# A change to a kernel

A Trainium2 kernel in raw Bass. Each change is traced through the code before it is run; then its result is given, and at the end why.

## The inputs

From the reference program:

~~~python
D_MODEL = 1024
BATCH = 1
SEQ = 512
DEPTH = 1
D_MIX = D_MODEL
HEAD_DIM = 64
GDN_HEADS = (D_MIX // 2) // HEAD_DIM
GDN_WIDTH = GDN_HEADS * HEAD_DIM
CONV_K = 4
CHUNK = 64
SWA_Q_HEADS = (D_MIX // 2) // HEAD_DIM
SWA_KV_HEADS = 2
SWA_GROUP = SWA_Q_HEADS // SWA_KV_HEADS
SWA_Q_WIDTH = SWA_Q_HEADS * HEAD_DIM
SWA_KV_WIDTH = SWA_KV_HEADS * HEAD_DIM
WINDOW = 128
BLOCK = 128
ROPE_THETA = 10000.0
N_GROUPS = 4
EXPERTS_PER_GROUP = 8
N_EXPERTS = N_GROUPS * EXPERTS_PER_GROUP
TOP_K = 2
D_EXPERT = D_MODEL // 4
EPS = 1e-6
IN_WIDTHS = (GDN_WIDTH, GDN_WIDTH, GDN_WIDTH, GDN_WIDTH, GDN_HEADS, GDN_HEADS,
             SWA_Q_WIDTH, SWA_KV_WIDTH, SWA_KV_WIDTH)
IN_WIDTH = sum(IN_WIDTHS)
MIX_OUT_WIDTH = GDN_WIDTH + SWA_Q_WIDTH
HEAD_DIM_2 = 128
HEADS_PER_GROUP = 4
DILATED_GROUPS = ((128, 1), (512, 4), (2048, 16))
N_GROUPS_2 = 3
N_ATTN_HEADS = N_GROUPS_2 * HEADS_PER_GROUP
ATTN_QKV_WIDTH = N_ATTN_HEADS * HEAD_DIM_2
BAND_BLOCK = 128
LRU_WIDTH = D_MODEL
def setup_inputs(seed=0):
    out = dict(first_inputs(seed))
    for name, value in second_inputs(seed + 1).items():
        if name != "x":
            out[name + "_2"] = value
    return out
def setup_inputs(seed=0):
    import zlib
    import numpy as np
    out = dict(_drawn_inputs(seed))
    spreads = {}
    factors = {'q_norm': 5.17,
     'k_norm': 5.405,
     'sinks': 63.76,
     'b_group': 22.529,
     'b_router': 7.832,
     'lru_b_x_2': 8.0,
     'lru_b_a_2': 8.0,
     'ffn2_norm_post_2': 3.785}
    for name, (base, spread) in spreads.items():
        noise = np.random.default_rng([zlib.crc32(name.encode()), seed]).standard_normal(out[name].shape)
        drawn = base * np.exp(spread * noise) if base else spread * noise
        out[name] = __import__('jax').numpy.asarray(drawn.astype(out[name].dtype))
    for name, factor in factors.items():
        out[name] = (out[name] * factor).astype(out[name].dtype)
    return out
~~~

## The kernel

This version passes the check below. Parts that the changes do not touch are left out, as marked.

~~~python
from contextlib import ExitStack
import numpy as np
import concourse.bass as bass
from concourse import mybir
F32 = mybir.dt.float32
F32R = mybir.dt.float32r
I32 = mybir.dt.int32
U32 = mybir.dt.uint32
BF16 = mybir.dt.bfloat16
ALU = mybir.AluOpType
ACT = mybir.ActivationFunctionType
AX_X = mybir.AxisListType.X
P = 128
T = 512
D = 1024
NT = T // P
KD = D // P
HD = 64
H = 8
# ... lines 20 to 22 left out
QKV = 1536
# ... lines 24 to 26 left out
NFF = FF // P
# ... lines 28 to 31 left out
RING = 6
SLOT = 2048
# ... lines 34 to 39 left out
def constants():
# ... lines 41 to 43 left out
    parts = {
# ... lines 45 to 61 left out
    half = HD // 2
# ... lines 63 to 92 left out
def build(nc, a, const_dram, out):
    ctx = ExitStack()
    with ctx:
        memory = ctx.enter_context(ExitStack())
        def sb(name, shape, dt=F32):
            tensors.append((name, shape))
            return memory.enter_context(nc.sbuf_tensor(name, shape, dt))
# ... lines 100 to 102 left out
        SUCCESSOR = {
# ... lines 104 to 118 left out
            "m_sigmoids": ("g_roots", 1), "l_mixed": ("g_diff", v), "l_rec": ("g_decay", v),
            "rec_high": ("w_squares", 1),
# ... lines 121 to 132 stand in the diff
            "out_stored": ("ada_loaded6", 16), "tables_loaded": ("ada_loaded7", 16), "g_exps": ("ada1_ps", 1),
        }
        def before(name):
            return SUCCESSOR[name][1] if name in SUCCESSOR else 0
        def S(name):
            if name in SUCCESSOR:
                return S(SUCCESSOR[name][0])
            if name not in sems:
                sems[name] = ctx.enter_context(nc.semaphore(name))
            return sems[name]
        tally = {}
        def nxt(e, name, by=1):
            key = (str(e.engine), name)
            tally[key] = tally.get(key, before(name)) + by
            e.wait_ge(S(name), tally[key])
# ... lines 148 to 158 left out
        ring = sb("ring", [P, RING, SLOT])
        X = sb("residual", [P, NT, D])
        hT = sb("hT", [P, KD, T])
# ... lines 162 to 171 left out
        HID = NFF * T
        GDN_SLOT = 1
        HI_AT = 24672
        split = {}
        typed = ctx.enter_context(ExitStack())
        for name, shape in tensors[:-1] + [("hid_high", [P, HID]), ("hid_low", [P, HID]), ("between", [P, HI_AT - 2 * HID]),
                                           ("hT_high", [P, KD * T])]:
            split[name] = typed.enter_context(nc.sbuf_tensor(name + "_split", shape, F32R))
        typed.close()
        for name, shape in tensors[:-1] + [("low_end", [P, 8192]), ("expert_out", [P, 8192]), ("small_end", [P, 2616]),
                                           ("places", [P, 4096]), ("h2_low", [P, 4096])]:
            view = ctx.enter_context(nc.sbuf_tensor(name + "_moe", shape, F32R))
            split.setdefault(name, view)
        bank = [ctx.enter_context(nc.psum_tensor(f"bank{i}", [P, 512], F32)) for i in range(8)]
        def region(at, width, pattern=None, base=None, **kw):
            r = (A if base is None else base)[:, at:at + width]
            return r.rearrange(pattern, **kw) if pattern else r
# ... lines 189 to 198 left out
        SLOTS = []
        FIRST = {}
# ... lines 201 to 203 left out
        def t_slots(w, c0, c1):
            return [w[:, n:n + 256].rearrange("(k p) n -> p k n", p=P) for n in range(c0, c1, 256)]
        def n_slots(w, c0, c1):
            return [w[r:r + 512, n:n + 512].rearrange("(k p) n -> p k n", p=P)
                    for n in range(c0, c1, 512) for r in (0, 512)]
# ... lines 209 to 211 left out
        plan("sq", n_slots(w_in, 2064, 2064 + 512))
        plan("skv", t_slots(w_in, 2576, 2832))
        plan("qkv", t_slots(w_in, 0, QKV))
# ... lines 215 to 217 left out
        MOE_AT = len(SLOTS)
# ... lines 219 to 223 left out
        for g in range(3):
            for i, name in enumerate("qkv"):
# ... lines 226 to 231 left out
        plan("gl1", t_slots(w_in2, 7680, 8704))
        plan("yr", t_slots(w_in2, 5632, 6656))
# ... lines 234 to 246 stand in the diff
                sp.dma_start(view, src).then_inc(loaded[i % RING], 16)
        def need(pe, i):
            pe.wait_ge(loaded[i % RING], 16 * (i // RING + 1))
# ... lines 250 to 254 left out
        wab = region(28752, KD * 16, "p (k n) -> p k n", n=16)
# ... lines 256 to 266 left out
        def sp_small(sp):
            sp.dma_start(K[:, 0:n_first], const_dram[:, 0:n_first]).then_inc(S("ident_loaded"), 16)
            at = 0
            for name, n in VEC1:
                sp.dma_start(vec1[at:at + n, :], chunked(a[name], n)).then_inc(S("vectors_loaded"), 16)
                at += n
        def sp_ada1(sp, first, count):
            for i in range(first, first + count):
                sp.dma_start(ada_w[:, i], w_ada[:, 256 * i:256 * i + 256].rearrange("(k p) n -> p k n", p=P))\
                  .then_inc(S(f"ada_loaded{i}"), 16)
        def sp_const(sp):
            sp.dma_start(K[:, n_first:n_keep], const_dram[:, n_first:n_keep]).then_inc(S("const_loaded"), 16)
        def sp_x(sp):
            for t in range(NT):
                sp.dma_start(X[:, t, :], a["x"][0, t * P:(t + 1) * P, :]).then_inc(S("x_loaded"), 16)
        def act_small(act):
            at, _ = WHERE["bucket0"]
            act.dma_start(buckets[0:33, :], const_dram[0:33, at:at + 1536]).then_inc(S("buckets_loaded"), 16)
            act.dma_start(btab[0:32, :], a["rel_bias_table_2"]).then_inc(S("buckets_loaded"), 16)
# ... lines 286 to 289 left out
        def act_rows(act):
# ... lines 291 to 293 left out
            act.dma_start(wab, w_in[:, 2048:2064].rearrange("(k p) n -> p k n", p=P)).then_inc(S("wab_loaded"), 16)
# ... lines 295 to 329 left out
        def dve_ada1(dve, slots):
            for i in slots:
# ... lines 332 to 339 left out
                mm.then_inc(S("ada_sums"), 1)
        def dve_mod(dve, m0, m1, sums):
# ... lines 342 to 347 left out
            dve.drain().then_inc(S("mod_ready"), 1)
        def pe_ada2(pe, u):
            pe_ada2_turn(pe, u - 1)
            if u % 2 == 0:
# ... lines 352 to 357 left out
                mm.then_inc(S("ada_ps"), 1)
        def act_ada2(act, u):
            if u % 2 == 0:
                nxt(act, "ada_ps")
                act.activation(ada_row[0:1, :], bank[7][0:1, 0:256], ACT.Copy).then_inc(S("ada_taken"), 1)
        def pe_ada2_turn(pe, u):
# ... lines 364 to 369 left out
            for j in range(2):
                c = slice(P * j, P * j + P)
                left, right = (ada_row[0:1, c], one[0:1, :]) if u % 2 == 0 else (ada_sum[:, u // 2 % 2, c], one)
                mm = pe.matmul(bank[7][:, 256 + 2 * u + j:257 + 2 * u + j], left, right, start=True, stop=True)
            if u % 2 == 1:
                mm.then_inc(S("slots_used"), 2)
            if u == 15:
                pe.drain().then_inc(S("ada_turned"), 1)
        def dve_ada2_part(dve, u):
            i = u // 2
            s = FIRST["ada2"] + 2 * i + 1
            w = slot_view(s, 256)
            acc = ada_sum[:, i % 2, :]
            if u % 2 == 0:
                dve.wait_ge(loaded[s % RING], 16 * (s // RING + 1))
                if i >= 2:
                    dve.wait_ge(S("slots_used"), FIRST["ada2"] + 2 * i - 2)
# ... lines 387 to 390 left out
            if u % 2 == 1:
                mm.then_inc(S("ada_acc"), 1)
# ... lines 393 to 424 stand in the diff
                for k in range(KD - 1):
                    mm = pe.transpose(bank[k][:, t * P:(t + 1) * P], xn1[:, t, k * P:(k + 1) * P], ident)
                    if t == NT - 1:
                        mm.then_inc(S("x_turned"), 1)
        def pe_turn1_last(pe):
            nxt(pe, "mod_ready")
            for t in range(NT):
                mm = pe.transpose(bank[KD - 1][:, t * P:(t + 1) * P], xn1[:, t, (KD - 1) * P:KD * P], ident)
            mm.then_inc(S("x_turned"), 1)
        def pe_hT(pe):
            nxt(pe, "hT_even")
            nxt(pe, "hT_odd")
        convT = region(0, QKV // P * T, "p (m t) -> p m t", t=T)
        qkv = region(6144, NT * QKV, "p (t n) -> p t n", n=QKV)
# ... lines 439 to 441 left out
        ab = region(20480, 64, "p (t n) -> p t n", n=16)
        sq = region(20544, 2048, "p (t n) -> p t n", n=512)
        skv = region(22592, 1024, "p (t n) -> p t n", n=256)
        convin = region(23616, 1040, "p (b t) -> p b t", b=2)
        xn1 = region(24656, 4096, "p (t n) -> p t n", n=D)
# ... lines 447 to 502 stand in the diff
            pe_gdn_sums(pe)
# ... lines 504 to 512 stand in the diff
            act.activation(squares_q, sq, ACT.Square)
            act.activation(squares_k, sk3, ACT.Square).then_inc(S("w_squares"), 1)
            for m in range(NM):
                i, j = m // 2, m % 2
                if j == 0:
                    nxt(act, "qkvT_ps")
                else:
                    act.wait_ge(S("slots_used"), FIRST["qkv"] + i + 1)
# ... lines 521 to 526 stand in the diff
                    nxt(act, "w_ss")
                    act.activation(w_r, w_ss, ACT.Sqrt, bias=eps, scale=1.0 / HD).then_inc(S("w_roots"), 1)
                if m == 3:
# ... lines 530 to 532 left out
                if m == 4:
                    nxt(act, "g_abs")
                    act.activation(g_e, g_s, ACT.Exp, scale=-1.0).then_inc(S("g_exp"), 1)
            for m in (NM - 2, NM - 1):
# ... lines 537 to 551 left out
                                             convacc[:, j, :], ALU.mult, ALU.add)
            i.then_inc(S("conv_done"), 1)
        def dve_proj1(dve):
# ... lines 555 to 566 stand in the diff
            for m in range(NM):
                dve_conv1(dve, m)
                if m == 0:
                    dve_swa_sums(dve)
                if m == 1:
                    dve_gdn_abs(dve)
                if m == 2:
                    nxt(dve, "w_roots")
# ... lines 575 to 586 stand in the diff
                i = dve.tensor_copy(z[:, t, :], bank[2 + t][:, :])
            i.then_inc(S("z_taken"), 1)
        def pe_qkv(pe):
            nxt(pe, "silu_done", NM)
            for t in range(NT):
                for g in range(3):
                    b = bank[(3 * t + g) % 2]
                    if 3 * t + g >= 2:
                        nxt(pe, "qkv_taken")
# ... lines 596 to 598 left out
        def act_qkv(act):
            for t in range(NT):
                for g in range(3):
                    nxt(act, "qkv_turned")
                    act.activation(qkv[:, t, 512 * g:512 * g + 512], bank[(3 * t + g) % 2][:, :], ACT.Copy)\
                       .then_inc(S("qkv_taken"), 1)
        small = region(28880, 1216)
        NW = H + 2
# ... lines 607 to 616 left out
        w_r = sm(48, 40, "p (t h) -> p t h", t=NT)
        w_mx, w_nmx, w_den, w_es = (sm(88 + 32 * i, 32) for i in range(4))
        sq4 = sq.rearrange("p t (h e) -> p t h e", e=HD)
# ... lines 620 to 627 stand in the diff
        Pw = region(23616, 1024, "p (b i k) -> p b i k", b=2, i=2)
        PwT = region(24656, 1024, "p (b i k) -> p b i k", b=2, i=2)
        TWO_PI = 2 * np.pi
# ... lines 631 to 635 left out
        def sp_positions(sp):
            sp.dma_start(pos_i, a["positions"][0].rearrange("(t p) -> p t", p=P),
                         allow_slow_non_contiguous=True).then_inc(S("positions_loaded"), 16)
        def dve_swa_sums(dve):
            nxt(dve, "w_squares")
            dve.tensor_reduce(w_ss[:, :, 0:H], squares_q.rearrange("p t (h e) -> p t h e", e=HD), AX_X, ALU.add)
            dve.tensor_reduce(w_ss[:, :, H:NW], squares_k.rearrange("p t (h e) -> p t h e", e=HD), AX_X, ALU.add)\
               .then_inc(S("w_ss"), 1)
        def dve_angles(dve):
            nxt(dve, "positions_loaded", 16)
# ... lines 646 to 653 left out
            dve.tensor_scalar(turns, turns, ROUND, None, ALU.subtract)
# ... lines 655 to 659 left out
            dve.drain()
            dve.scalar_tensor_tensor(turns, ang, -1.0, ang, ALU.mult, ALU.min)
# ... lines 662 to 672 stand in the diff
                k4 = sk3[:, t, :].rearrange("p (h e) -> p h e", e=HD)
# ... lines 674 to 679 stand in the diff
                shape = [P, heads, half]
# ... lines 681 to 688 stand in the diff
                dve.tensor_tensor(u[3], x2, c, ALU.mult)
                dve.drain()
                if heads == H:
                    dve.tensor_tensor(x1, u[0], u[1], ALU.subtract)
                    dve.tensor_tensor(x2, u[2], u[3], ALU.add)
                else:
                    for i in range(2):
                        dve.tensor_tensor(kk[:, t, :, i, 0:half], u[0], u[1], ALU.subtract)
                        dve.tensor_tensor(kk[:, t, :, i, half:HD], u[2], u[3], ALU.add)
                if t >= 1:
                    dve.drain()
        def pe_swa_turn(pe):
            nxt(pe, "w_qk")
            nxt(pe, "z_taken")
            for j in range(NPAIR):
                for t in range(NT):
                    pe.transpose(bank[j][:, t * P:(t + 1) * P], sq[:, t, j * P:(j + 1) * P], ident)
# ... lines 706 to 889 left out
        def dve_gdn_prep(dve):
# ... lines 891 to 903 left out
            scaled(dve, kn, kn, g_ss[:, :, H:2 * H]).then_inc(S("g_normed"), 1)
# ... lines 905 to 908 left out
            dve.drain().then_inc(S("g_scaled"), 1)
        def pool_gdn_prep(pool):
# ... lines 911 to 921 left out
            pool.drain().then_inc(S("g_parts"), 1)
        def act_gdn_prep(act):
            act.drain()
            act.activation(squares, qkv[:, :, 0:1024], ACT.Square).then_inc(S("g_squares"), 1)
# ... lines 926 to 935 left out
            act.activation(g_r, g_ss, ACT.Sqrt, bias=eps).then_inc(S("g_roots"), 1)
# ... lines 937 to 1050 left out
        def act_wo(act, i):
            act.wait_ge(loaded[wo_at(i)], 16 * ((FIRST["w_out"] + i) // RING + 1))
            for kk_ in range(2):
                mm = act.activation(wo_hi[i][:, kk_, :], slot_view(FIRST["w_out"] + i, D)[:, kk_, :], ACT.Copy)
            mm.then_inc(S("wo_high"), 1)
        def pool_wo(pool, i, q):
# ... lines 1057 to 1061 left out
            if q == 3:
                mm.then_inc(S("wo_low"), 1)
# ... lines 1064 to 1069 left out
        def pe_gdn_turned(pe, t, b):
# ... lines 1071 to 1073 left out
            mm.then_inc(S("o_turned"), 1)
        def pe_end_step(pe, s):
            if s == LAST:
                for k in range(4):
# ... lines 1078 to 1080 left out
                    mm.then_inc(S("swa_turned"), 1)
# ... lines 1082 to 1101 left out
        def pe_w_out(pe):
# ... lines 1103 to 1110 left out
            for t in range(NT):
                for half in range(2):
# ... lines 1113 to 1116 left out
                    if t < NT - 1 or half == 0:
                        mm.then_inc(S("out1_half"), 1)
                    else:
                        mm.then_inc(S("slots_used"), 4)
# ... lines 1121 to 1128 left out
        def pe_xn2(pe, t):
            for half in range(2):
# ... lines 1131 to 1134 left out
                mm.then_inc(S("x_turned"), 1)
# ... lines 1136 to 1144 left out
        def act_gdn_turned(act, t, b):
            nxt(act, "o_turned")
            act.activation(gdnT_hi[:, :, t * P:(t + 1) * P], bank[b][:, :].rearrange("p (k n) -> p k n", n=P), ACT.Copy)\
               .then_inc(S("o_high"), 1)
        def dve_gdn_turned(dve, t, b):
            nxt(dve, "o_high")
            c = slice(t * P, (t + 1) * P)
            dve.tensor_tensor(gdnT_lo[:, :, c], bank[b][:, :].rearrange("p (k n) -> p k n", n=P),
                              gdnT_hi[:, :, c].bitcast(F32), ALU.subtract).then_inc(S("o_low"), 1)
# ... lines 1154 to 1164 left out
        def act_end_step(act, s):
# ... lines 1166 to 1171 left out
            if s == LAST + 1:
                for k in range(4):
                    nxt(act, "swa_turned")
                    act.activation(swaT_hi[:, k, :], bank[SWA_BANKS[k]][:, :], ACT.Copy).then_inc(S("swa_high"), 1)
# ... lines 1176 to 1202 left out
        def dve_end_step(dve, s):
# ... lines 1204 to 1209 left out
            if s == LAST + 1:
                dve.wait_ge(S("g_Ml"), XAT[N_UNIT - 1, 4])
                dve_gate(dve, diag1, 16)
                for k in range(4):
                    nxt(dve, "swa_high")
                    dve.tensor_tensor(swaT_lo[:, k, :], bank[SWA_BANKS[k]][:, :], swaT_hi[:, k, :].bitcast(F32),
                                      ALU.subtract).then_inc(S("swa_low"), 1)
# ... lines 1217 to 1480 left out
        def act_h2T(act, t, scale, shift):
            nxt(act, "x_turned")
            for k in range(4):
                i = act.activation(hT[:, k, t * P:(t + 1) * P], bank[2 * t][:, k * P:(k + 1) * P], ACT.Identity,
                                   bias=shift[:, k:k + 1], scale=scale[:, k:k + 1])
# ... lines 1486 to 2083 left out
        def three(pe, dst, left, right, start, stop):
            for n, (l, r) in enumerate(((0, 0), (0, 1), (1, 0))):
                mm = pe.matmul(dst, left[l], right[r], start=start and n == 0, stop=stop and n == 2)
            return mm
        def pe_ffn(pe, tag):
            f = FIRST[tag]
            def parts(n, cols):
# ... lines 2091 to 2138 left out
                        mm.then_inc(S("tile_done"), 1)
# ... lines 2140 to 2194 left out
        def act_rows_in(act, post_name, pre_name, after=None):
# ... lines 2196 to 2200 left out
        def turned_of(t, half, at=(0, 2, 4, 6)):
# ... lines 2202 to 2207 left out
                    nxt(act, "tile_done")
# ... lines 2209 to 2370 left out
        def mix_raw(pe, n):
            pe.wait_ge(S(f"mix_raw{n % 3}"), 16 * (n // 3 + 1) + before(f"mix_raw{n % 3}"))
            cols = SLOTS[MIX + n].shape[-1]
            return raw(n)[:, 0:SLOTS[MIX + n].shape[1] * cols].rearrange("p (k n) -> p k n", n=cols)
        def pe_split_t(pe, dst, w, j, hi, lo, ready=None):
# ... lines 2376 to 2383 left out
        def pe_half(pe, n, j, w, hi, lo, ready=None):
            if n:
                nxt(pe, f"d_taken{j}")
            pe_split_t(pe, bank[j], w, j, hi, lo, ready).then_inc(S("d_ps0" if j == 0 else "slots_used"), 1)
        def half_ready(e, n, j):
            if j == 0:
                e.wait_ge(S("d_ps0"), SPLIT.index(n) + 1 + before("d_ps0"))
            else:
                e.wait_ge(S("slots_used"), MIX + n + 1)
# ... lines 2393 to 2501 left out
        def act_mix(act):
            mix_high(act, 1)
            act_coefficients(act)
            for n in range(GL0):
                mix_high(act, n + 2)
                for j in range(2):
                    if n < XR:
                        if j == 0:
                            if n == XR - 2:
                                for i in range(4):
                                    act.wait_ge(S(f"rec_stored{i}"), 16 + before(f"rec_stored{i}"))
# ... lines 2513 to 2516 left out
                    else:
                        m = 2 * (n - XR) + j
                        half_ready(act, n, j)
                        if m >= 2:
                            act.wait_ge(S("l_conv"), m - 1 + before("l_conv"))
                        act.activation(l_in[:, j, 3:3 + T], bank[j][:, :], ACT.Copy).then_inc(S(f"d_taken{j}"), 1)
# ... lines 2523 to 2538 left out
            for n in range(YR, REC_W):
                mix_high(act, n + 2)
                for j in range(2):
# ... lines 2542 to 2546 left out
                    act.activation(rec_hi[:, m, :], l_r(m), ACT.Copy).then_inc(S("rec_high"), 1)
            for n in range(4):
# ... lines 2549 to 2552 left out
                i.then_inc(S("m_high"), 1)
# ... lines 2554 to 2563 left out
        def dve_scores(dve, u):
# ... lines 2565 to 2575 left out
            if g == 2:
                dve.wait_ge(S(f"rec_stored{i}"), 16 + before(f"rec_stored{i}"))
# ... lines 2578 to 2595 left out
        def dve_conv(dve, m):
            j = m % 2
            if j == 0:
                dve.wait_ge(S("d_taken0"), SPLIT.index(XR + m // 2) + 1 + before("d_taken0"))
            else:
                dve.wait_ge(S("d_taken1"), SPLIT.index(XR + m // 2) + 1 + before("d_taken1"))
# ... lines 2602 to 2608 left out
        def dve_mix(dve):
            for n in range(GL0):
                for j in range(2):
# ... lines 2612 to 2614 left out
                    if n < XR and j == 1:
                        if n == XR - 2:
                            for i in range(4):
                                dve.wait_ge(S(f"rec_stored{i}"), 16 + before(f"rec_stored{i}"))
# ... lines 2619 to 2639 left out
            dve.wait_ge(S("mix_high"), SPLIT.index(n) + 1 + before("mix_high"))
            dve.tensor_tensor(low(n), raw(n), high(n).bitcast(F32), ALU.subtract).then_inc(S("last_low"), 1)
        def dve_merged(dve, n):
# ... lines 2643 to 2645 left out
            i.then_inc(S("m_low"), 1)
        def pool_mix(pool):
            for n in range(N_MIX):
                if n in SPLIT and n < N_MIX - 1:
                    mix_low(pool, n)
                for step in (2 * n - 4, 2 * n - 3):
# ... lines 2652 to 2655 left out
                    pool.wait_ge(S("d_o_taken"), u + 1 + before("d_o_taken"))
                    pool.wait_ge(S("d_p"), u + 1 + before("d_p"))
# ... lines 2658 to 2664 left out
                    if i == 3:
                        for b in range(4):
                            pool.wait_ge(S(f"rec_stored{b}"), (16 if g == 1 else 80) + before(f"rec_stored{b}"))
# ... lines 2668 to 2731 left out
        merged_hi.append(region(10240, T, base=split["hid_high"]))
# ... lines 2733 to 2746 left out
        def pe_lru(pe):
            nxt(pe, "attnT_ready")
            w_lru = [mix_raw(pe, LRU + which) for which in range(2)]
            pe.wait_ge(S("l_conv"), KD + before("l_conv"))
            for m in range(KD):
# ... lines 2752 to 2754 left out
                for which in range(2):
# ... lines 2756 to 2759 left out
                    if which == 0 and m == KD - 1:
                        mm.then_inc(S("slots_used"), 1)
                if m < KD - 1:
                    mm.then_inc(S("l_gate_ps"), 1)
                else:
                    mm.then_inc(S("slots_used"), 1)
        def pe_attn(pe):
            for i in range(4):
                w = mix_raw(pe, ATTN + i)
                for j in range(2):
# ... lines 2770 to 2779 left out
                    else:
                        mm.then_inc(S("slots_used"), 1)
        def act_lru(act):
            nxt(act, "l_c")
            for m in range(KD):
# ... lines 2785 to 2787 left out
                else:
                    act.wait_ge(S("slots_used"), MIX + LRU + 2)
# ... lines 2790 to 2795 left out
            for m in range(KD):
                act.activation(l_t[:, m, :], l_t[:, m, :], ACT.Tanh, scale=l_c[:, m:m + 1]).then_inc(S("l_tanh"), 1)
# ... lines 2798 to 2801 left out
        def act_coefficients(act):
            nxt(act, "l_abs")
            act.activation(l_e, l_z, ACT.Exp, scale=-1.0).then_inc(S("l_exp"), 1)
# ... lines 2805 to 2817 left out
        def dve_attn(dve, ms):
            for m in ms:
                if m % 2 == 0:
                    nxt(dve, "m_attn_ps")
                else:
                    dve.wait_ge(S("slots_used"), MIX + ATTN + m // 2 + 1)
                dve.tensor_tensor(g_a[:, m, :], g_a[:, m, :], bank[A_BANKS[m % 6]][:, :], ALU.mult)\
                   .then_inc(S("m_attn"), 1)
        def dve_lru(dve):
            for m in range(KD):
                dve.wait_ge(S("l_gates"), m + 1 + before("l_gates"))
# ... lines 2829 to 2844 left out
            for m in range(KD):
                if m % 2 == 0:
                    dve.wait_ge(S("d_taken0"), SPLIT.index(YR + m // 2) + 1 + before("d_taken0"))
                else:
                    dve.wait_ge(S("d_taken1"), SPLIT.index(YR + m // 2) + 1 + before("d_taken1"))
# ... lines 2850 to 2854 left out
        def pe_out2(pe):
# ... lines 2856 to 2858 left out
            def down(i):
                n = OUT2 + i
                if i < 3:
                    pe.wait_ge(S("mix_low"), SPLIT.index(n) + 1 + before("mix_low"))
# ... lines 2863 to 2871 left out
            for i in range(2):
# ... lines 2873 to 2877 left out
                mm.then_inc(S("slots_used"), 1)
            w = [down(i) for i in (2, 3)]
            for t in range(NT):
                for half in range(2):
# ... lines 2882 to 2884 left out
                    if t < NT - 1 or half == 0:
                        mm.then_inc(S("tile_done"), 1)
                    else:
                        mm.then_inc(S("slots_used"), 2)
                if t >= 2:
                    pe_xT(pe, t - 2)
        def sp_out(sp):
# ... lines 2892 to 2895 left out
            sp.wait_ge(S("out_stored"), 16 * NT + before("out_stored"))
        block = ctx.enter_context(nc.Block())
        def c1(i):
            return mod[:, i:i + 8]
        @block.sync
        def _(sp):
# ... lines 2902 to 2906 left out
            load(sp, 0, FIRST["ada2"])
            load(sp, FIRST["ada2"], MOE_AT - FIRST["ada2"])
# ... lines 2909 to 2918 left out
        def _(act):
            act_small(act)
            act_c(act)
# ... lines 2922 to 2930 stand in the diff
            act_swa_turn(act)
            act_swa(act)
# ... lines 2933 to 2935 left out
            nxt(act, "mod_ready")
            act_norm2(act, c1(32), c1(24))
# ... lines 2938 to 2945 left out
            act_rows_in(act, "ffn1_norm_post_2", "mix_norm_pre_2", FIRST["ffn1"] + 2 * NPAIRS)
            act_between(act, FIRST["ffn1_down"] + NPAIRS, "mix")
# ... lines 2948 to 2950 left out
            act_between(act, FIRST["w_out2"] + 4, "ffn2")
            act_ffn(act, "ffn2")
            act_rows_in(act, "ffn2_norm_post_2", None, FIRST["ffn2"] + 2 * NPAIRS)
            act_last(act, FIRST["ffn2_down"] + NPAIRS)
        @block.tensor
        def _(pe):
            pe_small(pe)
            pe_bias(pe)
            pe_ada1(pe, 0, 1)
# ... lines 2960 to 2966 stand in the diff
            pe_z(pe)
            pe_swa_turn(pe)
            pe_swa(pe)
            meet(pe)
            nxt(pe, "g_scaled")
            nxt(pe, "g_parts")
# ... lines 2973 to 2991 left out
        def _(dve):
            dve_small(dve)
            dve_bias(dve)
# ... lines 2995 to 3003 stand in the diff
            dve_z(dve)
            dve_swa_turn(dve)
# ... lines 3006 to 3008 left out
            dve_norm2(dve, c1(32), c1(24))
# ... lines 3010 to 3048 left out
~~~

## The check

Each version is built for the chip and then run in the instruction-level simulator with its race detector on. The run must end, and the outputs must be finite and agree with the reference within bounds. A version can fail by a data race, a semaphore race, a deadlock, NaN or inf, wrong values, a read of memory that it has not written, or a refusal by the build. The simulator fills memory that was never written with NaN and refuses most reads of bytes that still belong to an earlier tile. The race detector takes semaphore waits and drains, with what follows from them, as order. Queue order serves between TensorE's matmuls and transposes, except in the row-tile case below; on another engine it does not order a compute instruction's write after an earlier compute instruction's read, whatever the distance. It also counts as data races, when nothing orders them, two engines on one PSUM bank and 32-partition quadrant, reads included; two matmuls from different row tiles of one tiling mode into one bank and quadrant; and two Pool instructions in which different Q7 cores both read or both write the same 16 partitions, the cores being counted from each operand's start partition. A wait on an engine's compute instruction covers its earlier compute instructions. Most reads of SBUF or PSUM bytes last written under another tensor's name are refused, padding included.

## Change 1, to the kernel above

~~~diff
--- before.py
+++ after.py
@@ -121,12 +121,13 @@
             "rest_low": ("btab_ones", 1),
             "rest_raw1": ("sq_taken", 1), "rest_raw2": ("proj1_done", 1), "m_merged": ("g_G", 1), "ada_taken": ("conv_in", 12), "ada_acc": ("vectors_turned", 2), "w_recip": ("columns_ready", 1), "w_normed": ("cact_ready", 1),
             "h2_low": ("g_squares", 1), "w_split": ("g_ready", 1), "w_row_ps": ("g_sums", 1), "w_row": ("w_qT", 1), "iota_wide": ("ada_sums", 5),
-            "tile_done": ("x_loaded", 64), "m_high": ("r_wexp", 1), "m_low": ("r_taken", 1), "xT_high": ("g_MT", 8), "hT_low": ("g_X1", 8),
-            "swa_turned": ("buckets_loaded", 32), "swa_high": ("qkvT_ps", 6), "swa_low": ("positions_loaded", 16),
-            "wo_high": ("vectors_loaded", 80), "wo_low": ("ident_loaded", 16), "o_turned": ("wab_loaded", 16),
-            "o_high": ("qkv_taken", 12), "o_low": ("g_scaled", 1), "out1_half": ("brow_stored", 48),
+            "p1_high": ("x_loaded", 64), "tile_done": ("p1_high", 75), "m_high": ("r_wexp", 1), "m_low": ("r_taken", 1), "xT_high": ("g_MT", 8), "hT_low": ("g_X1", 8),
+            "p1_low_pool": ("buckets_loaded", 32), "swa_turned": ("p1_low_pool", 39), "swa_high": ("qkvT_ps", 6), "swa_low": ("positions_loaded", 16),
+            "h_high": ("vectors_loaded", 80), "h_low": ("ident_loaded", 16),
+            "wo_high": ("h_high", 80 + KD), "wo_low": ("h_low", 16 + KD), "o_turned": ("wab_loaded", 16),
+            "o_high": ("qkv_taken", 12), "o_low": ("g_scaled", 1), "p1_low_dve": ("brow_stored", 48), "out1_half": ("p1_low_dve", 52),
             "x1_new": ("rows_loaded", 128),
-            "g_parts": ("brow_ps", 1), "ada_ps": ("ab_ps", 1), "g_normed": ("brow_ready", 1), "skv_taken": ("const_loaded", 16),
+            "g_parts": ("brow_ps", 1), "g_normed": ("brow_ready", 1), "skv_taken": ("const_loaded", 16),
             "g_beta": ("vectors2_loaded", 128), "g_Tt": ("silu_done", 12), "g_Tm": ("qkv_turned", 12), "ada_turned": ("conv_done", 12), "ffn2_high": ("ffn1_high", 33), "ffn2_low": ("ffn1_low", 33),
             "ffn1_raw0": ("ada_loaded0", 16), "ffn1_raw1": ("ada_loaded1", 16), "ffn1_raw2": ("ada_loaded2", 16),
             "ffn2_raw0": ("ada_loaded3", 16), "ffn2_raw1": ("ada_loaded4", 16), "ffn2_raw2": ("ada_loaded5", 16),
@@ -234,13 +235,17 @@
         plan("rec", t_slots(a["w_rec_branch_2"][0], 0, D))
         plan("w_out2", d_slots(a["w_out_2"][0], D))
         ffn_slots("ffn2")
+        P1 = list(range(FIRST["sq"], FIRST["z"] + 2))
         loaded = [S(f"slot{i}_loaded") for i in range(RING)]
         def slot_view(i, n):
             return ring[:, i % RING, :].rearrange("p (k n) -> p k n", n=n)
         def load(sp, first, count):
             for i in range(first, first + count):
                 if i >= RING:
-                    sp.wait_ge(S("slots_used"), i - RING + 1)
+                    free = i - RING + 1
+                    if (i - RING) in (P1[7], P1[8]):
+                        free = P1[-1] + 1
+                    sp.wait_ge(S("slots_used"), free)
                 src = SLOTS[i]
                 n = src.shape[-1]
                 view = ring[:, i % RING, 0:src.shape[1] * n].rearrange("p (k n) -> p k n", n=n)
@@ -393,32 +398,40 @@
         def dve_ada2(dve):
             nxt(dve, "ada_turned")
             dve_mod(dve, 16, 48, bank[7][:, 256:288])
-        def act_norm(act, junk, scale, shift, mod_first=False):
+        def act_norm(act, junk):
             for t in range(NT):
                 act.activation(junk, X[:, t, :], ACT.Square, accum_out=ss[:, t:t + 1])
                 act.drain()
                 act.activation(rstd[:, t:t + 1], ss[:, t:t + 1], ACT.Sqrt, bias=eps, scale=1.0 / D)\
                    .then_inc(S("rms_ready"), 1)
-            if mod_first:
-                nxt(act, "mod_ready")
-            for k in range(0, KD, 2):
-                nxt(act, "x_turned", 2 if k else 1)
-                i = act.activation(hT[:, k, :], bank[k][:, :], ACT.Identity, bias=shift[:, k:k + 1],
+        def act_hT(act, scale, shift):
+            nxt(act, "mod_ready")
+            for k in range(KD):
+                nxt(act, "x_turned")
+                if k % 2 == 0:
+                    act.activation(hT[:, k, :], bank[k][:, :], ACT.Identity, bias=shift[:, k:k + 1],
                                    scale=scale[:, k:k + 1])
-            tally[(str(act.engine), "x_turned")] += 1
-            i.then_inc(S("hT_even"), 1)
+                    act.drain()
+                    act.activation(h_hi[:, k, :], hT[:, k, :], ACT.Copy).then_inc(S("h_high"), 1)
+                else:
+                    act.activation(h_hi[:, k, :], bank[k][:, :], ACT.Identity, bias=shift[:, k:k + 1],
+                                   scale=scale[:, k:k + 1]).then_inc(S("h_high"), 1)
         def dve_xn(dve, xn):
             for t in range(NT):
                 nxt(dve, "rms_ready")
                 dve.reciprocal(ss[:, t:t + 1], rstd[:, t:t + 1])
                 dve.drain()
                 dve.tensor_scalar(xn[:, t, :], X[:, t, :], ss[:, t:t + 1], None, ALU.mult).then_inc(S("xn_ready"), 1)
-        def dve_scale(dve, scale, shift):
-            for k in range(1, KD, 2):
-                nxt(dve, "x_turned", 2)
-                i = dve.tensor_scalar(hT[:, k, :], bank[k][:, :], scale[:, k:k + 1], shift[:, k:k + 1],
+        def dve_hT(dve, scale, shift):
+            for k in range(KD):
+                nxt(dve, "h_high")
+                if k % 2:
+                    nxt(dve, "x_turned", 2)
+                    dve.tensor_scalar(hT[:, k, :], bank[k][:, :], scale[:, k:k + 1], shift[:, k:k + 1],
                                       ALU.mult, ALU.add)
-            i.then_inc(S("hT_odd"), 1)
+                    dve.drain()
+                dve.tensor_tensor(h_lo[:, k, :], hT[:, k, :], h_hi[:, k, :].bitcast(F32), ALU.subtract)\
+                   .then_inc(S("h_low"), 1)
         def pe_turn1(pe):
             for t in range(NT):
                 nxt(pe, "xn_ready")
@@ -447,56 +460,89 @@
         junk1 = region(1024, D)
         convacc = region(24656, 1024, "p (b t) -> p b t", b=2)
         NM = QKV // P
-        def pe_gemm_t(pe, s, nk, rhs, banks, ready, free=None):
-            need(pe, s)
+        h_hi = region(16384 - HID, 4096, "p (k t) -> p k t", base=split["hid_low"], t=T)
+        h_lo = split["hT"]
+        P1_HI = [region(6144, 2048, base=split["hid_high"]), region(8192, 2048, base=split["hid_high"]),
+                 region(12288 - HID, 2048, base=split["hid_low"]), region(14336 - HID, 2048, base=split["hid_low"])]
+        skv_hi = region(0, 2176, "p (k n) -> p k n", base=split["hid_high"], n=272)
+        ab_lo = region(2176, 128, "p (k n) -> p k n", base=split["hid_high"], n=16)
+        SKV, Z = FIRST["skv"], FIRST["z"]
+        def p1_hi(s, n):
+            if s == SKV:
+                return skv_hi[:, :, 0:256]
+            if s >= Z:
+                flat_ = split["ring"][:, 1 + s - Z, :]
+            else:
+                flat_ = P1_HI[s if s < SKV else (s - 1) % 4]
+            return flat_.rearrange("p (k n) -> p k n", n=n)
+        def p1_lo(s, n):
+            return split["ring"][:, s % RING, :].rearrange("p (k n) -> p k n", n=n)
+        def act_p1(act, s):
             n = SLOTS[s].shape[-1]
-            w = ring[:, s % RING, 0:nk * n].rearrange("p (k n) -> p k n", n=n)
-            for j in range(n // P):
-                if free is not None:
-                    free(j)
-                for k in range(nk):
-                    mm = pe.matmul(banks[j][:, :], w[:, k, j * P:(j + 1) * P], rhs[:, k, :],
-                                   start=(k == 0), stop=(k == nk - 1))
-                if j < n // P - 1:
-                    mm.then_inc(S(ready), 1)
-            return mm
-        def pe_gemm_n(pe, s, lhs, banks):
+            act.wait_ge(loaded[s % RING], 16 * (s // RING + 1))
+            if s >= Z:
+                act.wait_ge(S("slots_used"), P1[7 + s - Z] + 1)
+            elif s - 1 >= 4:
+                old = s - 4 if s - 5 >= SKV else s - 5
+                act.wait_ge(S("slots_used"), old + 1)
+            if s == SKV:
+                nxt(act, "wab_loaded", 16)
+                act.activation(skv_hi[:, :, 256:272], wab, ACT.Copy)
+            act.activation(p1_hi(s, n), slot_view(s, n), ACT.Copy).then_inc(S("p1_high"), 1)
+        def p1_low(e, s, done):
+            n = SLOTS[s].shape[-1]
+            e.wait_ge(S("p1_high"), s + 1 + before("p1_high"))
+            w = slot_view(s, n)
+            parts = 1 if done == "p1_low_dve" else 4
+            k = w.shape[1] // parts
+            for q in range(parts):
+                c = slice(q * k, q * k + k)
+                i = e.tensor_tensor(p1_lo(s, n)[:, c, :], w[:, c, :], p1_hi(s, n)[:, c, :].bitcast(F32), ALU.subtract)
+            if s == SKV:
+                i = e.tensor_tensor(ab_lo, wab, skv_hi[:, :, 256:272].bitcast(F32), ALU.subtract)
+            i.then_inc(S(done), 1)
+        def need_low(pe, s):
+            nxt(pe, "p1_low_dve" if s < SKV or s >= Z else "p1_low_pool")
+        def pe_gemm_n(pe, s, banks, first=False):
             for half in range(2):
-                need(pe, s + half)
-                w = slot_view(s + half, 512)
-                for t in range(NT):
-                    for k in range(4):
-                        mm = pe.matmul(banks[t][:, :], lhs(4 * half + k, t), w[:, k, :],
-                                       start=(half == 0 and k == 0), stop=(half == 1 and k == 3))
+                need_low(pe, s + half)
+                w = (p1_hi(s + half, 512), p1_lo(s + half, 512))
+                for i in range(4):
+                    k = 4 * half + i
+                    if first and k == 0:
+                        nxt(pe, "h_low", 4)
+                    elif first and k >= 4:
+                        nxt(pe, "h_low")
+                    for t in range(NT):
+                        c = slice(t * P, (t + 1) * P)
+                        mm = three(pe, banks[t][:, :], (h_hi[:, k, c], h_lo[:, k, c]), [x[:, i, :] for x in w],
+                                   k == 0, k == KD - 1)
                 mm.then_inc(S("slots_used"), 1)
         def tokens(k, t):
             return hT[:, k, t * P:(t + 1) * P]
         def pe_proj1(pe):
-            pe_gemm_n(pe, FIRST["sq"], tokens, bank[2:6])
-            nxt(pe, "wab_loaded", 16)
-            for t in range(NT):
+            pe_gemm_n(pe, FIRST["sq"], bank[0:4], True)
+            nxt(pe, "sq_taken")
+            need_low(pe, SKV)
+            lo = p1_lo(SKV, 256)
+            for t in range(NT):
+                c, b = slice(t * P, (t + 1) * P), bank[2 + t]
                 for k in range(KD):
-                    mm = pe.matmul(bank[6][:, 16 * t:16 * t + 16], tokens(k, t), wab[:, k, :],
-                                   start=(k == 0), stop=(k == KD - 1))
-            mm.then_inc(S("ab_ps"), 1)
-            nxt(pe, "sq_taken")
-            need(pe, FIRST["skv"])
-            w = slot_view(FIRST["skv"], 256)
-            for t in range(NT):
-                for k in range(KD):
-                    mm = pe.matmul(bank[2 + t][:, 0:256], tokens(k, t), w[:, k, :],
-                                   start=(k == 0), stop=(k == KD - 1))
+                    pe.matmul(b[:, 0:272], h_hi[:, k, c], skv_hi[:, k, :], start=(k == 0), stop=False)
+                    pe.matmul(b[:, 0:256], h_hi[:, k, c], lo[:, k, :], start=False, stop=False)
+                    pe.matmul(b[:, 256:272], h_hi[:, k, c], ab_lo[:, k, :], start=False, stop=False)
+                    mm = pe.matmul(b[:, 0:272], h_lo[:, k, c], skv_hi[:, k, :], start=False, stop=(k == KD - 1))
             mm.then_inc(S("slots_used"), 1)
             for i in range(NM // 2):
                 s = FIRST["qkv"] + i
-                need(pe, s)
-                w = slot_view(s, 256)
+                need_low(pe, s)
+                w = (p1_hi(s, 256), p1_lo(s, 256))
                 for j in range(2):
                     if i > 0:
                         nxt(pe, "conv_in")
                     for k in range(KD):
-                        mm = pe.matmul(bank[j][:, :], w[:, k, j * P:(j + 1) * P], hT[:, k, :],
-                                       start=(k == 0), stop=(k == KD - 1))
+                        mm = three(pe, bank[j][:, :], [x[:, k, j * P:(j + 1) * P] for x in w],
+                                   (h_hi[:, k, :], h_lo[:, k, :]), k == 0, k == KD - 1)
                     if j == 0:
                         mm.then_inc(S("qkvT_ps"), 1)
                 mm.then_inc(S("slots_used"), 1)
@@ -504,9 +550,11 @@
             nxt(pe, "conv_in", 2)
         def pe_z(pe):
             nxt(pe, "skv_taken")
-            pe_gemm_n(pe, FIRST["z"], tokens, bank[2:6])
+            pe_gemm_n(pe, FIRST["z"], bank[2:6])
         def act_proj1(act):
             act.activation(g_ea, row("a_log").unsqueeze(1).broadcast_to([P, NT, H]), ACT.Exp)
+            for s in range(SKV, SKV + 3):
+                act_p1(act, s)
             nxt(act, "proj1_done")
             act.activation(g_beta, b_in, ACT.Sigmoid).then_inc(S("g_beta"), 1)
             nxt(act, "skv_taken")
@@ -521,6 +569,11 @@
                 if m >= 2:
                     nxt(act, "conv_done")
                 act.activation(convin[:, j, 3:3 + T], bank[j][:, :], ACT.Copy).then_inc(S("conv_in"), 1)
+                if j == 0 and i < 4:
+                    act_p1(act, FIRST["qkv"] + i + 2)
+                if m == NM - 1:
+                    act_p1(act, Z)
+                    act_p1(act, Z + 1)
                 if m >= 2:
                     act.activation(convT[:, m - 2, :], convacc[:, j, :], ACT.Silu).then_inc(S("silu_done"), 1)
                 if m == 2:
@@ -555,12 +608,13 @@
             dve.memset(convin[:, :, 0:3], 0.0)
             dve.wait_ge(S("slots_used"), FIRST["sq"] + 2)
             for t in range(NT):
-                i = dve.tensor_copy(sq[:, t, :], bank[2 + t][:, :])
+                i = dve.tensor_copy(sq[:, t, :], bank[t][:, :])
             i.then_inc(S("sq_taken"), 1)
-            nxt(dve, "ab_ps")
-            dve.tensor_copy(ab, bank[6][:, 0:64].rearrange("p (t n) -> p t n", n=16)).then_inc(S("proj1_done"), 1)
             dve_angles(dve)
             dve.wait_ge(S("slots_used"), FIRST["skv"] + 1)
+            for t in range(NT):
+                i = dve.tensor_copy(ab[:, t, :], bank[2 + t][:, 256:272])
+            i.then_inc(S("proj1_done"), 1)
             for t in range(NT):
                 i = dve.tensor_copy(skv[:, t, :], bank[2 + t][:, 0:256])
             i.then_inc(S("skv_taken"), 1)
@@ -575,12 +629,14 @@
                     dve.reciprocal(w_ss, w_r).then_inc(S("w_recip"), 1)
                 if m == 5:
                     dve_gdn_gate(dve)
-                if m == 6:
+                if m == 8:
                     nxt(dve, "w_normed")
                     nxt(dve, "rotation")
-                if 6 <= m < 6 + NT:
-                    dve_rope(dve, m - 6)
+                if 8 <= m < 8 + NT:
+                    dve_rope(dve, m - 8)
             dve.drain().then_inc(S("w_qk"), 1)
+            for s in (Z, Z + 1):
+                p1_low(dve, s, "p1_low_dve")
         def dve_z(dve):
             dve.wait_ge(S("slots_used"), FIRST["z"] + 2)
             for t in range(NT):
@@ -620,8 +676,8 @@
         sk3 = skv[:, :, 0:128]
         ada_row = sm(800, 256)
         ada_sum = region(25680, 512, "p (i n) -> p i n", i=2)
-        squares_q = region(16384, 2048, "p (t n) -> p t n", t=NT)
-        squares_k = region(18432, 512, "p (t n) -> p t n", t=NT)
+        squares_q = region(3072, 2048, "p (t n) -> p t n", t=NT)
+        squares_k = region(5120, 512, "p (t n) -> p t n", t=NT)
         kk = region(25680, 1024, "p (t g i e) -> p t g i e", t=NT, g=2, i=2)
         q_T = region(0, 2048, "p (j t) -> p j t", base=hflat, t=T)
         k_T = region(2048, 1024, "p (g t) -> p g t", base=hflat, t=T)
@@ -662,11 +718,14 @@
             dve.drain()
             dve.tensor_scalar(turns, turns, float(np.pi / 2), None, ALU.add).then_inc(S("angles"), 1)
         def pool_swa_prep(pool):
+            for s in range(SKV, FIRST["qkv"] + 4):
+                p1_low(pool, s, "p1_low_pool")
             nxt(pool, "w_recip")
             for t in range(NT):
                 k4 = sk3[:, t, :].rearrange("p (h e) -> p h e", e=HD)
                 pool.tensor_tensor(sq4[:, t], sq4[:, t], w_ss[:, t, 0:H].unsqueeze(2).broadcast_to([P, H, HD]), ALU.mult)
                 pool.tensor_tensor(k4, k4, w_ss[:, t, H:NW].unsqueeze(2).broadcast_to([P, 2, HD]), ALU.mult)
+            p1_low(pool, FIRST["qkv"] + 4, "p1_low_pool")
             nxt(pool, "rows_loaded", 16 * len(ROWS))
             pool.drain()
             for t in range(NT):
@@ -674,6 +733,7 @@
                 pool.tensor_tensor(sq4[:, t], sq4[:, t], row("q_norm").unsqueeze(1).broadcast_to([P, H, HD]), ALU.mult)
                 i = pool.tensor_tensor(k4, k4, row("k_norm").unsqueeze(1).broadcast_to([P, 2, HD]), ALU.mult)
             i.then_inc(S("w_normed"), 1)
+            p1_low(pool, FIRST["qkv"] + 5, "p1_low_pool")
         def dve_rope(dve, t):
             half = HD // 2
             for heads, src in ((H, sq4[:, t]), (2, sk3[:, t, :].rearrange("p (h e) -> p h e", e=HD))):
@@ -681,8 +741,9 @@
                 c = cos[:, t, :].unsqueeze(1).broadcast_to(shape)
                 s = sin[:, t, :].unsqueeze(1).broadcast_to(shape)
                 x1, x2 = src[:, :, 0:half], src[:, :, half:HD]
-                base = 16384 + 1024 * (t % 2) + (0 if heads == H else 2048)
-                u = [region(base + 256 * i, heads * half, "p (h f) -> p h f", f=half) for i in range(4)]
+                base = 27472 if heads == H else 28496
+                u = [region(base + heads * half * i, heads * half, "p (h f) -> p h f", f=half) for i in range(4)]
+                dve.drain()
                 dve.tensor_tensor(u[0], x1, c, ALU.mult)
                 dve.tensor_tensor(u[1], x2, s, ALU.mult)
                 dve.tensor_tensor(u[2], x1, s, ALU.mult)
@@ -2922,9 +2983,14 @@
             act_rows(act)
             act_bias_store(act)
             nxt(act, "x_loaded", 16 * NT)
-            act_norm(act, junk1, c1(8), c1(0), mod_first=True)
+            act_norm(act, junk1)
             nxt(act, "brow_stored", 48)
             nxt(act, "rows_loaded", 16 * len(ROWS))
+            act.wait_ge(S("x_turned"), 1)
+            act.wait_ge(S("ada_sums"), 2)
+            for s in (0, 1):
+                act_p1(act, s)
+            act_hT(act, c1(8), c1(0))
             act_proj1(act)
             act_qkv(act)
             act_gdn_prep(act)
@@ -2960,7 +3026,6 @@
             pe_turn1(pe)
             pe_ada1(pe, 1, 7)
             pe_turn1_last(pe)
-            pe_hT(pe)
             nxt(pe, "const_loaded", 16)
             pe_proj1(pe)
             pe_qkv(pe)
@@ -2995,9 +3060,11 @@
             nxt(dve, "x_loaded", 16 * NT)
             dve_xn(dve, xn1)
             dve_ada1(dve, (1, 2, 4, 6, 7))
+            for s in (0, 1):
+                p1_low(dve, s, "p1_low_dve")
             nxt(dve, "ada1_ps")
             dve_mod(dve, 0, 16, bank[7][:, 0:16])
-            dve_scale(dve, c1(8), c1(0))
+            dve_hT(dve, c1(8), c1(0))
             nxt(dve, "rows_loaded", 16 * len(ROWS))
             dve_proj1(dve)
             dve_gdn_prep(dve)
~~~

### Trace

1. The diff, hunk by hunk.
   - SUCCESSOR: `p1_high`, `p1_low_pool`, `h_high`, `h_low`, `p1_low_dve` join existing chains; `ada_ps` leaves `ab_ps`.
   - `load`: ring refills after P1[7] and P1[8] wait longer.
   - `act_norm`/`dve_scale` split into `act_hT`/`dve_hT`, which write `h_hi`, `h_lo`.
   - Projections: high/low splits (`act_p1`, `p1_low`); sq goes to banks 0-3, skv plus ab to banks 2-5 at columns 0:272; z high parts go to ring places 1, 2.
   - `act_proj1`/`dve_proj1`: new split calls, ab copy from banks 2-5, rope at m 8..11, z lows on DVE.
   - squares move to 3072..5632; Pool lows interleaved; rope scratch moves to 27472..28752.
   - Block lists: new calls and two bare waits in act; `pe_hT` dropped.

2. Slot numbers. sq is 0, 1; skv is 2; qkv is 3..8. The z plan is left out, but `FIRST["z"] + 2` and the constant 75 = 64 + 11 agree with z at 9, 10. P1 has 11 entries.

3. Do the chained totals match? `p1_high` gets 11 increments in the order 0,1 (block), 2,3,4 (`act_proj1`), 5..8 (j == 0, i = 0..3), 9,10 (m = 11), so waiting for `s + 1 + before` names the right one. Pool lows are 2..6, 7, 8: seven, 32 + 7 = 39. DVE lows are 0,1,9,10: 48 + 4 = 52. `h_high` and `h_low` get 8 each: 88 and 24. All agree.

4. Can a new increment meet an older wait on the shared semaphore? ACT passes `x_loaded` 64 and `brow_stored` 48 before its first `act_p1`; DVE's `p1_low` follows that through `p1_high`. `h_low` follows `x_turned`, which needs the identity load. Successors `tile_done`, `swa_turned`, `out1_half` are incremented by PE, which waited for every low first. Ordered.

5. The transposed banks. PE increments `x_turned` 8 times; ACT now waits 1..8 and DVE 2,4,6,8, so later tallies stay at 8. For odd k both engines read bank k: ACT writes `h_hi` and increments `h_high`; DVE does `nxt(dve, "h_high")` before its read. No bank is shared at once. For even k ACT drains between writing `hT` and reading it. For odd k DVE drains likewise. `h_lo` overwrites `hT` only after that read, under `hT_split`, and PE reads that same name.

6. May PE overwrite those banks? sq starts in banks 0-3 after `nxt(pe, "h_low", 4)`, meaning k = 0..3 are read out. k = 4..7 each wait one more. skv enters banks 2-5 after all 8 and after `sq_taken`. qkv uses banks 0, 1 after the same wait. z enters 2-5 after `skv_taken`, which follows the ab copies on DVE. Closed for all eight banks.

7. skv accumulation: one start at k = 0 over 0:272 clears the bank, and the other three forms per k use start=False over already written columns. The Trainium skill's PSUM page gives clearing by whole bank and quadrant, with adding where the bit is set. Columns 256:272 get hi·hi, hi·lo and lo·hi; 0:256 likewise. Correct.

8. High buffers. P1_HI index is 0,1 for slots 0,1; 2,3 for 3,4; 0..3 for 5..8. Waits: s=5 gives old=0, wait 1; s=6 wait 2; s=7 gives old=3, wait 4; s=8 wait 5. Each names the slot formerly in that buffer. z waits 8 and 9, so ring places 1 and 2 (slots 7, 8) are free. Loads 13 and 14 wait 11, after z is used. Load 9 waits 4, load 10 waits 5.

9. Does the in-place low break a reader? `p1_low` waits `p1_high`, so ACT has read the raw slot; PE waits the low. Pool's four pieces cover k 0..7, the DVE's single piece covers 4. A full 2048 words carry the ring_split name.

10. Deadlock trial. Pool needs highs 5, 6 (ACT m = 0, 2) before `w_recip`. DVE gives `w_recip` at m = 2 after ACT's `w_roots` at m = 2. PE i = 3 uses slot 6, whose low precedes `w_recip`, so nothing circles. PE i = 4 needs low 7: Pool after scaling, ACT at m = 4. PE i = 5 needs low 8: ACT at m = 6, Pool after `w_normed`, which beyond low 7 needs rows only. DVE waits `w_normed` at m = 8. ACT at m = 11 has waited slots_used 9 already. z lows need highs 10, 11 of `p1_high`, issued there. Progress holds.

11. Memory reuse. `skv_hi` 0..2176 and `ab_lo` to 2304 underlie convT 0..4; ACT writes convT[0] at m = 2, after PE's qkv results, hence after skv matmuls and the Pool read. squares 3072..5632 meet convT[6] at m = 8, after `w_ss` was awaited at m = 2. `act_qkv` overwrites 6144..12288 after `qkv_turned`, later than all qkv matmuls. Names: those A regions are written before they are read.

12. Rope scratch: 27472 + 1024 = 28496, plus 256 = 28752, exactly where `wab` starts. The new leading `dve.drain()` orders reuse between t. The angle buffers' addresses are left out.

13. First highs over `ada_w`: its address is left out. `x_turned` 1 and `ada_sums` 2 cover the PE's first ada step and two DVE slots; `h_hi` and slots 3, 4 follow `mod_ready`. `h_hi` (16384..20480) must live until z finishes; `dve_z` waits z's slots_used, while the gdn_prep destinations are left out.

14. Dropped names: `ab_ps` had one successor, `ada_ps`, now with base 0. `hT_even` and `hT_odd` have no printed successor. The old ab matmul in bank 6 and its wait vanish together.

15. Weighing: no printed line yields a fault. The riskiest access is z's high part written into ring places 1 and 2, closed by `P1[7 + s - Z] + 1` and by `free = P1[-1] + 1`. What remains is the lifetime of `h_hi` beside unseen gdn buffers. The forecast is a pass.

Verdict before the run: it passes the check (chance of passing: 72 in 100).

### Result

The version passed the check. It also gave the right result on a Trainium2 chip.

## Why change 1 passed

A near version failed with a data race:

~~~text
PsumBankConflict: PSUM bank conflict (core 0): PE WRITE(bank2) and the earlier Activation READ(bank2) both use PSUM bank 2, partitions 0-31, and nothing orders them: the earlier instruction is Activation instruction #37 and engine PE is only synchronized with Activation instructions through #35.
Prior Instruction I-588 : ACT Activation wait:S[x_turned]>=3 out=[dt.float32@hT_set+1024:[[4096, 128], [1, 512]]] in=[dt.float32@bank2_set:[[512, 128], [1, 512]], dt.float32@mod_set+2:[[48, 128], [1, 1]], dt.float32@mod_set+10:[[48, 128], [1, 1]], 0] func=ActivationFunctionType.Identity 
[cut]
~~~

From that version to this one:

~~~diff
--- before.py
+++ after.py
@@ -510,5 +510,7 @@
                 for i in range(4):
                     k = 4 * half + i
-                    if first:
+                    if first and k == 0:
+                        nxt(pe, "h_low", 4)
+                    elif first and k >= 4:
                         nxt(pe, "h_low")
                     for t in range(NT):
@@ -520,5 +522,5 @@
             return hT[:, k, t * P:(t + 1) * P]
         def pe_proj1(pe):
-            pe_gemm_n(pe, FIRST["sq"], bank[2:6], True)
+            pe_gemm_n(pe, FIRST["sq"], bank[0:4], True)
             nxt(pe, "sq_taken")
             need_low(pe, SKV)
@@ -607,5 +609,5 @@
             dve.wait_ge(S("slots_used"), FIRST["sq"] + 2)
             for t in range(NT):
-                i = dve.tensor_copy(sq[:, t, :], bank[2 + t][:, :])
+                i = dve.tensor_copy(sq[:, t, :], bank[t][:, :])
             i.then_inc(S("sq_taken"), 1)
             dve_angles(dve)
@@ -740,6 +742,7 @@
                 s = sin[:, t, :].unsqueeze(1).broadcast_to(shape)
                 x1, x2 = src[:, :, 0:half], src[:, :, half:HD]
-                base = 16384 + 1024 * (t % 2) + (0 if heads == H else 2048)
-                u = [region(base + 256 * i, heads * half, "p (h f) -> p h f", f=half) for i in range(4)]
+                base = 27472 if heads == H else 28496
+                u = [region(base + heads * half * i, heads * half, "p (h f) -> p h f", f=half) for i in range(4)]
+                dve.drain()
                 dve.tensor_tensor(u[0], x1, c, ALU.mult)
                 dve.tensor_tensor(u[1], x2, s, ALU.mult)
~~~

The place where it could most easily have broken is the overlap of the first sq matmuls with the reads of the transposed input in banks 0-7. ACT and DVE read bank k to form `hT`, `h_hi` and `h_lo`, and PE starts sq once only some k are done. At k = 0 PE writes all four output banks, one per t. Here they are `bank[0:4]`, and PE first does `nxt(pe, "h_low", 4)`. The fourth `h_low` follows `h_high` 4 and DVE's own reads of banks 1 and 3, so every read of banks 0-3 by either engine is done. Banks 4-7 may still be in use, and PE does not write them then.

The near version used `bank[2:6]` and waited for one `h_low` before k = 0. Its t = 0 matmul then wrote bank 2. The message names exactly that: PE WRITE(bank2) against the ACT read with `x_turned>=3`, which is the k = 2 activation, and PE was synchronized with ACT only through #35 while that read is #37. The check's rule decides: two engines on one bank and quadrant need an order. The Trainium skill's PSUM page makes the same collision a hardware error. The later skv writes to banks 2-5 come after all eight `h_low`.

The trace in hindsight. The forecast was right. Step 6 decided it, with `nxt(pe, "h_low", 4)` and banks 0-3; step 5 supports it. Step 15 ranked the ring places as the riskiest access, while the near run shows the banks were. The pass settles, for the simulator, the doubts of steps 12 and 13 on angle buffers, `ada_w` and the lifetime of `h_hi`, which rested on left-out lines, as did step 2's z slots. Step 12 did not say why the scratch moved: the old scratch lies between 16384 and 20288, inside the words of `h_hi` (16384 to 20480) that z still reads. That near-version fault is not run separately, and this version does not have it.

To carry over. When a matmul group starts before its inputs' PSUM banks are all read out, list every bank its first k step writes and check that the wait before it covers the last reader of each, not just the operand for that k.
